# A change to a kernel

A Trainium2 kernel in raw Bass. Each change is traced through the code before it is run; then its result is given, and at the end why.

## The inputs

From the reference program:

~~~python
D_MODEL = 1024
BATCH = 1
SEQ = 256
DEPTH = 1
RET_HEADS = 4
RET_QK_DIM = 128
RET_V_DIM = 256
RET_CHUNK = 128
RET_QK_W = RET_HEADS * RET_QK_DIM
RET_V_W = RET_HEADS * RET_V_DIM
NA_HEADS = 8
NA_HEAD_DIM = 64
NA_W = NA_HEADS * NA_HEAD_DIM
GRID_W = 64
NA_WIN_ROWS = 8
NA_WIN_COLS = 16
NA_Q_BLOCK_COLS = 16
NA_K_BLOCK_COLS = 32
NA_REL_ROWS = 2 * NA_WIN_ROWS - 1
NA_REL_COLS = 2 * NA_WIN_COLS - 1
D_FF = 2816
RMS_EPS = 1e-6
ROPE_BASE = 10000.0
NEG_INF = -1e30
MIX_SPLITS = (RET_QK_W, RET_QK_W, RET_V_W, RET_V_W, NA_W, NA_W, NA_W, D_MODEL, D_MODEL)
MIX_IN_W = sum(MIX_SPLITS)
DEPTH_2 = 2
N_MIXERS = 2
N_MOBA_LAYERS = (DEPTH_2 + 1) // 2
N_DIFF_LAYERS = DEPTH_2 // 2
MOBA_HEAD_DIM = 64
MOBA_HEADS = D_MODEL // MOBA_HEAD_DIM
MOBA_BLOCK = 256
MOBA_TOPK = 3
MOBA_Q_CHUNK = 16
DIFF_HEAD_DIM = 64
DIFF_HEADS = D_MODEL // (2 * DIFF_HEAD_DIM)
DIFF_Q_BLOCK = 128
D_FF_2 = 4 * D_MODEL
ROPE_THETA = 500000.0
MOBA_ROT = MOBA_HEAD_DIM // 4
LN_EPS = 1e-5
def setup_inputs(seed=0):
    out = dict(first_inputs(seed))
    for name, value in second_inputs(seed + 1).items():
        if name != "x":
            out[name + "_2"] = value
    return out
def setup_inputs(seed=0):
    import zlib
    import numpy as np
    out = dict(_drawn_inputs(seed))
    spreads = {}
    factors = {'na_rel_bias': 8.0,
     'ffn2_post_norm': 3.357,
     'diff_lam_q1_2': 5.783,
     'diff_lam_k1_2': 4.168,
     'diff_lam_k2_2': 3.695,
     'diff_subln_g_2': 8.0}
    for name, (base, spread) in spreads.items():
        noise = np.random.default_rng([zlib.crc32(name.encode()), seed]).standard_normal(out[name].shape)
        drawn = base * np.exp(spread * noise) if base else spread * noise
        out[name] = __import__('jax').numpy.asarray(drawn.astype(out[name].dtype))
    for name, factor in factors.items():
        out[name] = (out[name] * factor).astype(out[name].dtype)
    return out
~~~

## The kernel

This version passes the check below. Parts that the changes do not touch are left out, as marked.

~~~python
from contextlib import ExitStack
import math
import numpy as np
import concourse.bass as bass
from concourse import mybir
ALU = mybir.AluOpType
ACT = mybir.ActivationFunctionType
AX = mybir.AxisListType
F32 = mybir.dt.float32
F32R = mybir.dt.float32r
U32 = mybir.dt.uint32
I32 = mybir.dt.int32
P = 128
SEQ = 256
NT = SEQ // P
D = 1024
KD = D // P
BANK = 512
D_FF = 2816
FF_B = 256
N_FF = D_FF // FF_B
# ... lines 22 to 27 left out
UNIT = 2048
RING = 6
AHEAD = 4
LEAD = 3
RET_H, RET_DK, RET_DV = 4, 128, 256
NA_H, NA_D = 8, 64
# ... lines 34 to 40 left out
ALPHA = 4.0 ** 0.25
# ... lines 42 to 61 left out
T_MLP1, T_MLP2 = 0, N_TURN
PB_MIX, PB_MOBA = 0, N_MIX
PB_DIFF = N_MIX + len(QKV_BLOCKS)
S_FFN1, S_MIX, S_FFN2, S_MOBA, S_MLP1, S_DIFF, S_MLP2 = range(7)
LAST_UNIT = {S_FFN1: U_MIX - 1, S_MIX: U_FFN2 - 1, S_FFN2: U_MOBA - 1, S_MOBA: U_MLP1 - 1, S_MLP1: U_DIFF - 1,
             S_DIFF: U_MLP2 - 1, S_MLP2: N_UNITS - 1}
# ... lines 68 to 73 stand in the diff
def quarter_bank(b, t, h):
    if b >= 1 and b - 1 in BY_UNIT:
        return 2 * t + h
# ... lines 77 to 90 stand in the diff
VEC_LOADS, VEC_LOADS_2, CONST_LOADS = 16 * 4, 16 * 3, 16 * 9
ATTENTION = [(0, [], []), (1, [], []), (2, [], []), (3, [], ["H0"]), (4, [], ["H1"]), (5, [], ["S0"]),
             (6, [], ["S1", "W0"]), (7, [], ["S2", "O0", "W1"]), (8, [], ["S3", "O1", "W2"]),
             (9, ["H2"], ["O2", "W3"])]
MOBA_SLOTS = ATTENTION + [(10, ["H3", "O3"], ["S4"]), (11, ["S5"], ["W4", "S6"]), (12, ["O4", "W5", "S7"], ["O5", "W6"]),
                          (13, ["O6", "W7"], ["O7"]), (14, [], [])]
# ... lines 97 to 108 left out
def ring_slot(u):
    return u % RING
def landed(u):
    return 32 * (u // RING + 1)
class Steps:
    def __init__(self, sem):
        self.sem, self.n = sem, 0
    def inc(self, ins):
        ins.then_inc(self.sem, 1)
        self.n += 1
    def wait(self, eng):
        eng.wait_ge(self.sem, self.n)
def two_blocks_kernel(nc, d, out):
    with ExitStack() as ctx:
        def sb(name, shape, dt=F32):
            return ctx.enter_context(nc.sbuf_tensor(name, shape, dt))
        def sem(name):
            return ctx.enter_context(nc.semaphore(name))
# ... lines 127 to 130 left out
        lo_w = at("lo_w", [P, RING, UNIT], w_base)
        hi_w = sb("hi_w", [P, RING, UNIT], F32R)
        x = sb("x", [P, NT, D])
        xT_both = sb("xT", [P, KD, 2, SEQ], F32R)
        xT_hi, xT_lo = xT_both[:, :, 0, :], xT_both[:, :, 1, :]
# ... lines 136 to 154 left out
        aff_a = sb("aff_a", [P, 4, KD])
        aff_b = sb("aff_b", [P, 4, KD])
# ... lines 157 to 162 left out
        rstd = sb("rstd", [P, NT])
# ... lines 164 to 171 left out
        shift = sb("shift", [P, NT])
# ... lines 173 to 175 left out
        bst = sb("bst", [P, NT, 2, 6])
        rel_dram = nc.dram_tensor("rel_scratch", (REL_USED * NA_H, GRID * P), F32, kind="Internal").ap()
        mod_dram = nc.dram_tensor("mod_scratch", (96, P), F32, kind="Internal").ap()
        ps = ctx.enter_context(nc.psum_tensor("ps", [P, 8 * BANK], F32))
        def bank(b, n=1):
            return ps[:, b * BANK:(b + n) * BANK]
        def part(off, n, t=None):
# ... lines 183 to 186 left out
        zt = part(2048, NT * D, NT)
# ... lines 188 to 198 left out
        bias = [part(10240, 512, NT), part(10752, 512, NT)]
# ... lines 200 to 229 left out
        quarter_f32 = [aux[:, 3072:3584], aux[:, 3584:4096]]
        sq_dump = part(0, 4 * BANK, 4)
        w_landed = [sem(f"w_landed{i}") for i in range(RING)]
        w_hi, w_lo, w_used = sem("w_hi"), sem("w_lo"), sem("w_used")
# ... lines 234 to 236 left out
        turned_hi_done, turned_lo_done = sem("turned_hi"), sem("turned_lo")
        part_done = sem("part_done")
        sq_done = sem("sq_done")
        shift_done = sem("shift_done")
        x_quarter, z_quarter = sem("x_quarter"), sem("z_quarter")
# ... lines 242 to 247 stand in the diff
        x_new = sem("x_new")
        xsq_done, rstd_x_done = sem("xsq_done"), sem("rstd_x_done")
        proj_out = sem("proj_out")
        rot_done, headT, headT_out = sem("rot_done"), sem("headT"), sem("headT_out")
        mod_landed = [sem("mod_landed0"), sem("mod_landed1")]
# ... lines 253 to 269 left out
        at_s, at_m, at_e, at_w, at_t, at_p, at_sq, at_o, at_out = (
            sem("at_" + n) for n in ("scores", "max", "exp", "weights", "weightsT", "weightsT_out", "squares",
# ... lines 272 to 275 left out
        block = ctx.enter_context(nc.Block())
        def wait_part(eng, s, t, n):
            if (t, n) == (1, 1):
                eng.wait_ge(w_used, LAST_UNIT[s] + 1)
            elif (t, n) == (1, 0) and s in BY_UNIT:
                eng.wait_ge(w_used, LAST_UNIT[s])
# ... lines 282 to 285 left out
        def tile(t):
            return slice(t * P, (t + 1) * P)
        def half_cols(h):
            return slice(h * BANK, (h + 1) * BANK)
        @block.sync
        def _(sp):
            def slot_free(u):
                if u >= RING:
                    sp.wait_ge(w_used, u + 1 - RING)
            def unit(u, src, k):
                slot_free(u)
                dst = w_raw[:, ring_slot(u), :].rearrange("p (k n) -> p k n", k=k)
                sp.dma_start(dst, src).then_inc(w_landed[ring_slot(u)], 32)
            def swiglu_in(u, w, i, half):
                slot_free(u)
                dst = w_raw[:, ring_slot(u), :].rearrange("p (k g f) -> p k g f", k=4, g=2)
                for g in range(2):
                    src = w[:, 4 * half:4 * half + 4, g, i * FF_B:(i + 1) * FF_B]
                    sp.dma_start(dst[:, :, g, :], src).then_inc(w_landed[ring_slot(u)], 16)
            def swiglu(u0, w_in, w_out):
                w_in = w_in.rearrange("(k p) (g f) -> p k g f", p=P, g=2)
                w_out = w_out.rearrange("(b k p) n -> p b k n", p=P, k=2)
                def out_unit(u, i):
# ... lines 309 to 311 left out
                    sp.dma_start(dst, src).then_inc(w_landed[ring_slot(u)], 32)
# ... lines 313 to 393 left out
            for t in range(NT):
                for h in range(2):
# ... lines 396 to 399 left out
                    sp.dma_start(out[0, tile(t), half_cols(h)], x[:, t, half_cols(h)]).then_inc(stored, 16)
            sp.wait_ge(stored, 16 * NT * 2)
        @block.tensor
        def _(pe):
            def low_ready(u):
                pe.wait_ge(w_lo, u + 1)
# ... lines 406 to 409 left out
            def in_unit(u, lhs, c0, banks, first, last, ch=None, part=False, tiles=range(NT), middle=None):
# ... lines 411 to 413 left out
                for t in tiles:
                    for k in range(4):
# ... lines 416 to 420 left out
                        mm = three(bank(banks[t]), lhs[0][:, c, tile(t)], lhs[1][:, c, tile(t)], rhi[:, k, :],
                                   rlo[:, k, :], first and k == 0, last and k == 3)
                    if t == NT - 1:
                        mm.then_inc(w_used, 1)
                    elif part:
                        mm.then_inc(part_done, 1)
            def down_part(u, h, c0, t, n, first, last):
                rhi = hi_w[:, ring_slot(u), :].rearrange("p (k n) -> p k n", k=2)
                rlo = lo_w[:, ring_slot(u), :].rearrange("p (k n) -> p k n", k=2)
                for k in range(2):
                    mm = three(bank(2 * t + n), h[0][:, h[2] + c0 + k, tile(t)], h[1][:, h[2] + c0 + k, tile(t)],
                               rhi[:, k, half_cols(n)], rlo[:, k, half_cols(n)], first and k == 0, last and k == 1)
                return mm
            def down_unit(u, h, c0, first):
                low_ready(u)
                for t in range(NT):
                    for n in range(2):
                        mm = down_part(u, h, c0, t, n, first, False)
                mm.then_inc(w_used, 1)
            def down_tail(s, units, last_T, src, lo_done=hidT_lo):
# ... lines 441 to 450 left out
                for (u, h, c0, b), n in order:
                    low_ready(u)
                    pe.wait_ge(lo_done, b + 1)
                    mm = down_part(u, h, c0, 0, n, False, u == units[-1][0])
                    if u == units[-1][0]:
                        mm.then_inc(part_done, 1)
                for u, h, c0, b in units:
                    mm = down_part(u, h, c0, 1, 0, False, u == units[-1][0])
                mm.then_inc(part_done, 1)
                for i, (u, h, c0, b) in enumerate(units):
                    down_part(u, h, c0, 1, 1, False, u == units[-1][0]).then_inc(w_used, 1)
                    if src is x and i < 2:
                        x_quarter_T(s + 1, 0, i, src)
                    if src is zt and i >= 1:
                        x_quarter_T(s + 1, 0, i - 1, src)
            def x_quarter_T(b, t, h, src):
                if b == 0:
# ... lines 468 to 477 stand in the diff
                if u <= 1:
                    pe.wait_ge(first_lo, u + 1)
                else:
                    low_ready(u)
                if by_pairs(b, t, half):
                    pe.wait_ge(xT_lo_pair, pair_no(b, t))
                elif u == 0 and t == 0:
                    pe.wait_ge(first_x, 1)
                else:
                    pe.wait_ge(xT_lo_done, entry_quarter(b, t, half))
                rhi = hi_w[:, ring_slot(u), :].rearrange("p (k n) -> p k n", k=4)
                rlo = lo_w[:, ring_slot(u), :].rearrange("p (k n) -> p k n", k=4)
                for k in range(4):
                    if u <= 1 and k == 2:
                        low_ready(u)
                        pe.wait_ge(xT_lo_done, entry_quarter(b, t, half))
                    if k == 2 and between is not None:
                        between()
                    if by_pairs(b, t, half) and k == 2:
                        pe.wait_ge(xT_lo_done, entry_quarter(b, t, half))
                    mm = three(bank(4 + 2 * block + t), xT_hi[:, 4 * half + k, tile(t)], xT_lo[:, 4 * half + k, tile(t)],
                               rhi[:, k, :], rlo[:, k, :], half == 0 and k == 0, half == 1 and k == 3)
                if t == NT - 1:
                    mm.then_inc(w_used, 1)
            def entry(u0, b, src):
                def second_tile_T():
                    x_quarter_T(b, 1, 0, src)
                    x_quarter_T(b, 1, 1, src)
                first_three = [(u0, 0, 0), (u0 + 1, 0, 1), (u0 + 2, 1, 0)]
                for u, block, half in first_three:
                    entry_unit(u, b, 0, block, half, second_tile_T if src is zt and block == 1 else None)
                    if src is x and half == 1:
# ... lines 510 to 515 stand in the diff
                        off = off0 + c * SEQ + t * P
                        mm = pe.transpose(ps[:, off:off + P], src[:, t, col0 + c * P:col0 + (c + 1) * P], ident[:, :])
                return mm
            def chunks_of(src, col0, n, off0):
                for c in range(n):
                    transposes(src, col0 + c * P, 1, off0 + c * SEQ).then_inc(chunksT, 1)
# ... lines 522 to 538 left out
            def swiglu(s, u0, b0, src, sums=None):
                def gate_up(u, b, i, half, busy=True):
                    if half == 0 and busy:
                        pair_free(b)
                    pair = 4 + 2 * (i % 2)
# ... lines 544 to 566 left out
            def mlp(s, u0, b0, t0):
                def up_turned(j):
                    u, pair = u0 + turned_up(j), 4 + 2 * (j % 2)
# ... lines 570 to 574 left out
                    whi = hi_w[:, ring_slot(u), :].rearrange("p (k f) -> p k f", k=KD)
                    wlo = lo_w[:, ring_slot(u), :].rearrange("p (k f) -> p k f", k=KD)
                    for f in range(2):
                        dst, cols = bank(pair + f), slice(f * P, (f + 1) * P)
                        for k in range(KD):
                            both = xT_both[:, k, :, :].rearrange("p s n -> p (s n)")
                            if k > 0:
                                pe.matmul(dst[:, 0:SEQ], wlo[:, k, cols], xT_hi[:, k, :], start=False, stop=False)
                            mm = pe.matmul(dst, whi[:, k, cols], both, start=k == 0, stop=k == KD - 1)
                            if k == 0:
                                pe.matmul(dst[:, 0:SEQ], wlo[:, k, cols], xT_hi[:, k, :], start=False, stop=False)
                    mm.then_inc(w_used, 1)
# ... lines 587 to 593 stand in the diff
                    pe.wait_ge(hidT_lo, b0 + 1)
                    down_unit(u0 + 4 + half, mlp_hT[0], 2 * half, half == 0)
                hidden_T(b0 + 1, 1, 4)
                for j in range(2):
                    up_turned(j)
                    pe.wait_ge(hidT_lo, b0 + 2)
# ... lines 600 to 608 left out
            def proj(u0, pb, b, half, tiles=range(NT)):
                if b >= 2 and half == 0 and 0 in tiles:
                    pe.wait_ge(proj_out, pb + b - 1)
                pair = 4 + 2 * (b % 2)
# ... lines 613 to 632 left out
            def ret_scores(h):
# ... lines 634 to 636 left out
                for m in range(NT):
                    off = (h % 2) * BANK + m * SEQ
                    mm = pe.matmul(ps[:, off:off + SEQ], kT[:, h, m * P:(m + 1) * P], qT[:, h, :],
                                   start=True, stop=True)
                mm.then_inc(ret_s, 1)
            def ret_outputs(h):
# ... lines 643 to 647 left out
                for t in range(NT):
                    for m in range(NT):
                        off = (2 + h % 2) * BANK + t * RET_DV
                        mm = pe.matmul(ps[:, off:off + RET_DV],
                                       ret_probs[h % 2][:, m * SEQ + t * P:m * SEQ + (t + 1) * P],
                                       v_nat[:, m, h * RET_DV:(h + 1) * RET_DV], start=m == 0, stop=m == NT - 1)
                mm.then_inc(ret_y, 1)
            def na_scores_of(pair):
                pe.wait_ge(headT_out, 4)
                pe.wait_ge(ret_p, RET_H)
                if pair >= 1:
                    pe.wait_ge(at_m, 2 * pair)
                for e in range(2):
                    row = slice(NA_D * e, NA_D * e + NA_D)
                    for t in range(NT):
                        off = e * BANK + t * SEQ
                        mm = pe.matmul(ps[:, off:off + SEQ], nqT[row, pair, t * P:(t + 1) * P], nkT[row, pair, :],
                                       start=True, stop=True)
                mm.then_inc(at_s, 2)
            def na_weights_T(h):
# ... lines 668 to 671 left out
                for m in range(NT):
                    for t in range(NT):
                        off = 2 * BANK + m * SEQ + t * P
                        src = na_probs[h % 2][:, t * SEQ + m * P:t * SEQ + (m + 1) * P]
                        mm = pe.transpose(ps[:, off:off + P], src, ident[:, :])
                mm.then_inc(at_t, 1)
            def na_outputs_of(pair):
# ... lines 679 to 681 left out
                for m in range(NT):
                    for e in range(2):
                        h = 2 * pair + e
                        mm = pe.matmul(ps[NA_D * e:NA_D * e + NA_D, 3 * BANK:3 * BANK + SEQ], nv[:, m, h * NA_D:(h + 1) * NA_D],
# ... lines 686 to 717 left out
            for n in range(2):
                pe.wait_ge(proj_out, PB_MIX + N_MIX - 1 + n)
                pair = 6 - 2 * n
# ... lines 721 to 741 left out
            def attention(s, u0, pb, hb, ab, ch_o, diff):
# ... lines 743 to 749 left out
                def scores(c):
# ... lines 751 to 753 left out
                    for e in range(2):
# ... lines 755 to 757 left out
                        mm = pe.matmul(ps[:, e * BANK + P:e * BANK + 3 * P], q2T[half][row, j, P:SEQ],
# ... lines 759 to 765 left out
                def weights_T(c):
# ... lines 767 to 774 left out
                    for j in range(n):
                        off = 2 * BANK + j * P
                        mm = pe.transpose(ps[:, off:off + P], src[:, j * P:(j + 1) * P], ident[:, :])
                    mm.then_inc(at_t, 1)
                def outputs(c):
# ... lines 780 to 783 left out
                    if not diff:
# ... lines 785 to 789 left out
                        for e in range(2):
                            mm = pe.matmul(ps[mine[e], off + P:off + SEQ], v2[:, 1, v_of[e]],
                                           moba_probsT[:, e * 3 * P + SEQ:(e + 1) * 3 * P], start=False, stop=True)
                        mm.then_inc(at_o, 1)
# ... lines 794 to 799 left out
                def outputs_T(pair):
                    pe.wait_ge(at_out, 2 * pair + 2)
                    pe.wait_ge(at_norm, NORMED[pair])
# ... lines 803 to 814 left out
                def last_quarter(n, t, c):
# ... lines 816 to 818 left out
                    for k in range(c, c + 2):
                        if t == 0:
                            pe.wait_ge(ch_lo, ch_o + 4 + k + 1)
                        mm = three(bank(4 + n + 2 * t), xT_hi[:, 4 + k, tile(t)], xT_lo[:, 4 + k, tile(t)],
# ... lines 823 to 829 left out
                for slot, between, events in DIFF_SLOTS if diff else MOBA_SLOTS:
# ... lines 831 to 845 left out
                    elif slot == 14:
                        low_ready(u0 + 14)
                        last_quarter(0, 0, 0)
                        low_ready(u0 + 15)
                        last_quarter(1, 0, 0)
                        last_quarter(0, 0, 2).then_inc(part_done, 1)
                        last_quarter(1, 0, 2).then_inc(part_done, 1)
# ... lines 853 to 860 stand in the diff
                        if not diff:
                            modulation_rows()
                        else:
                            quadrant_sums(PIECES_A, N_PIECE - PIECES_A, 3)
                    if slot == 5 and diff:
                        modulation_rows_2()
            attention(S_MOBA, U_MOBA, PB_MOBA, 4, NA_H, CH_MOBA_O, False)
            mlp(S_MLP1, U_MLP1, B_MLP1, T_MLP1)
            attention(S_DIFF, U_DIFF, PB_DIFF, 8, NA_H + 8, CH_DIFF_O, True)
            mlp(S_MLP2, U_MLP2, B_MLP2, T_MLP2)
        @block.scalar
        def _(act):
            def split_hi(u):
                if u >= N_UNITS:
                    return
                act.wait_ge(w_landed[ring_slot(u)], landed(u))
                act.activation(hi_w[:, ring_slot(u), :], w_raw[:, ring_slot(u), :], ACT.Copy).then_inc(w_hi, 1)
            def split_hi_half(u, h):
                cols = slice(h * UNIT // 2, (h + 1) * UNIT // 2)
                act.wait_ge(w_landed[ring_slot(u)], landed(u))
                ins = act.activation(hi_w[:, ring_slot(u), cols], w_raw[:, ring_slot(u), cols], ACT.Copy)
                if h == 1:
                    ins.then_inc(w_hi, 1)
            def chunk_his(first, n, off, dst, dst0, scale=None):
                for k in range(n):
                    act.wait_ge(chunksT, first + (k | 1) + 1 - (CH_RET + KD if first >= CH_DIFF_O else CH_RET))
                    src = ps[:, off(k):off(k) + SEQ]
                    act.activation(dst[:, dst0 + k, :], src, ACT.Copy,
                                   scale=1.0 if scale is None else scale[:, k:k + 1]).then_inc(ch_act, 1)
            def quarter_out(b, t, h, scale, offset=None):
                n = entry_quarter(b, t, h)
                act.wait_ge(xT_done, n)
                if n > 2:
                    act.wait_ge(xT_lo_done, n - 2)
                for c in range(4):
                    k = 4 * h + c
                    src = bank(quarter_bank(b, t, h))[:, c * P:(c + 1) * P]
                    dst = quarter_f32[quarter_buffer(b, t, h)][:, c * P:(c + 1) * P]
                    if offset is None:
                        ins = act.activation(dst, src, ACT.Copy, scale=scale[:, k:k + 1])
                    else:
                        ins = act.activation(dst, src, ACT.Identity, scale=scale[:, k:k + 1], bias=offset[:, k:k + 1])
# ... lines 903 to 908 stand in the diff
            def normalise(s, t):
                act.wait_ge(shift_done, 2 * (s - S_MOBA) + t + 1)
                for h in range(2):
                    z = zt[:, t, half_cols(h)]
                    act.activation(z, z, ACT.Identity, scale=rstd[:, t:t + 1], bias=shift[:, t:t + 1])\
                       .then_inc(z_quarter, 1)
# ... lines 915 to 917 left out
            def x_squares(s, t):
                if s >= 0:
                    act.wait_ge(x_quarter, quarter(s, t, 1))
                act.activation(zt[:, t, :], x[:, t, :], ACT.Square, accum_out=sq_x[:, t:t + 1]).then_inc(xsq_done, 1)
            def after_rms(s, next_unit, scale, offset=None):
# ... lines 923 to 927 left out
                quarter_out(b, 0, 0, scale, offset)
                quarter_out(b, 0, 1, scale, offset)
                out_squares(s, 1, 1)
                if offset is None:
                    x_squares(s, 0)
                quarter_out(b, 1, 0, scale, offset)
                quarter_out(b, 1, 1, scale, offset)
                if offset is None:
                    x_squares(s, 1)
                split_hi(next_unit + 3)
            def after_ln(s, next_unit):
# ... lines 939 to 946 stand in the diff
                quarter_out(b, 1, 0, scale, offset)
                quarter_out(b, 1, 1, scale, offset)
                split_hi(next_unit + 3)
            def small_vectors():
                act.wait_ge(small_in, 2)
                act.activation(dk[:, 1, :], dk[:, 0, :], ACT.Exp, scale=-1.0).then_inc(small_exp, 1)
                act.activation(lam[:, 2:4], lam[:, 0:2], ACT.Exp).then_inc(small_exp, 1)
            def swiglu(u0, b0, n, between=None):
                def activation(b, i):
                    act.wait_ge(w_used, u0 + 2 if i == 0 else u0 + 3 * i + 1 + (i == N_FF - 1) * -1)
                    if i >= 1:
                        act.wait_ge(hid_done, b)
                    for t in range(NT):
                        pair = 4 + 2 * (i % 2)
                        ins = act.activation(act_s[:, t, 0:FF_B], ps[:, (pair + t) * BANK:(pair + t) * BANK + FF_B],
                                             ACT.Silu, scale=rstd_x[:, t:t + 1])
                    ins.then_inc(act_done, 1)
                def hidden_hi(b, i):
                    act.wait_ge(hidT, b + 1)
                    off = (4 + 2 * (i % 2)) * BANK
                    hi, _, c0 = ffn_hT[i % 3]
# ... lines 968 to 987 left out
                next_unit = u0 + 3 * N_FF
# ... lines 989 to 994 left out
            def mlp(u0, b0, t0):
                def activation(b, i):
                    act.wait_ge(w_used, u0 + 2 if i == 0 else u0 + 4 * i)
                    if i >= 1:
                        act.wait_ge(hid_done, b)
                    pair = 4 + 2 * (i % 2)
                    act.activation(act_s, bank(pair, 2).rearrange("p (t n) -> p t n", t=NT), ACT.Relu)\
                       .then_inc(act_done, 1)
                def hidden_hi(b, i):
                    act.wait_ge(hidT, b + 1)
                    pair = 4 + 2 * (i % 2)
                    hi, _, c0 = mlp_hT[i % 2]
                    act.activation(hi[:, c0:c0 + 4, :], bank(pair, 2).rearrange("p (c n) -> p c n", c=4),
                                   ACT.Copy).then_inc(hidT_hi, 1)
                def low_part(j):
                    act.wait_ge(w_used, u0 + turned_up(j) + 1)
                    if j >= 1:
                        act.wait_ge(up_sum, t0 + j)
                    pair = bank(4 + 2 * (j % 2), 2).rearrange("p (f s n) -> p f s n", f=2, s=2)
                    act.activation(turned_lo, pair[:, :, 1, :], ACT.Copy).then_inc(up_low, 1)
                def turned_hi(j):
                    act.wait_ge(up_sq, t0 + j + 1)
                    hi, _, c0 = turned_hT[j % 4]
                    act.activation(hi[:, c0:c0 + 2, :], turned_sq, ACT.Copy).then_inc(turned_hi_done, 1)
# ... lines 1019 to 1092 left out
            for slot in range(2 * N_MIX):
# ... lines 1094 to 1126 left out
                if 0 <= slot - 19 < NA_H and slot % 2 == 1:
                    pair = (slot - 19) // 2
# ... lines 1129 to 1275 left out
            act.wait_ge(shift_done, NT * (S_MLP2 - S_MOBA) + 1)
            z = zt[:, 0, half_cols(1)]
            act.activation(z, z, ACT.Identity, scale=rstd[:, 0:1], bias=shift[:, 0:1]).then_inc(side_normed, 1)
            root_of(S_MLP2, 1)
        @block.vector
        def _(vec):
            steps = Steps(vec_step)
            def then(ins):
                steps.inc(ins)
                steps.wait(vec)
            def split_lo(u):
                if u >= N_UNITS:
                    return
                vec.wait_ge(w_hi, u + 1)
                vec.tensor_tensor(lo_w[:, ring_slot(u), :], w_raw[:, ring_slot(u), :], hi_w[:, ring_slot(u), :].bitcast(F32),
                                  ALU.subtract).then_inc(w_lo, 1)
            def split_lo_half(u, h):
                cols = slice(h * UNIT // 2, (h + 1) * UNIT // 2)
                vec.wait_ge(w_hi, u + 1)
                ins = vec.tensor_tensor(lo_w[:, ring_slot(u), cols], w_raw[:, ring_slot(u), cols],
                                        hi_w[:, ring_slot(u), cols].bitcast(F32), ALU.subtract)
                if h == 0:
                    steps.inc(ins)
                else:
                    steps.wait(vec)
                    ins.then_inc(w_lo, 1)
            def chunk_los(first, n, off, hi, lo, dst0, scale=None):
                for k in range(n):
                    vec.wait_ge(ch_act, first + (k | 1) + 1)
                    src = ps[:, off(k):off(k) + SEQ]
                    h = hi[:, dst0 + k, :].bitcast(F32)
                    if scale is None:
                        ins = vec.tensor_tensor(lo[:, dst0 + k, :], src, h, ALU.subtract)
                    else:
# ... lines 1310 to 1315 stand in the diff
                if by_pairs(b, t, h):
                    vec.wait_ge(xT_pair, pair_no(b, t))
                    then(vec.tensor_copy(hi[:, 0:2, :], src[:, 0:2, :]))
                    vec.tensor_tensor(lo[:, 0:2, :], src[:, 0:2, :], hi[:, 0:2, :].bitcast(F32), ALU.subtract)\
                       .then_inc(xT_lo_pair, 1)
                    hi, lo, src = hi[:, 2:4, :], lo[:, 2:4, :], src[:, 2:4, :]
                vec.wait_ge(xT_out, entry_quarter(b, t, h))
                then(vec.tensor_copy(hi, src))
                vec.tensor_tensor(lo, src, hi.bitcast(F32), ALU.subtract).then_inc(xT_lo_done, 1)
            def rsqrt(dst, src, n, scale, eps):
# ... lines 1326 to 1352 left out
            def rms_part(s, row, weight, t, n):
                vec.wait_ge(sq_done, quarter(s, t, n))
# ... lines 1355 to 1368 left out
            def after_rms(s, next_unit, row, weight):
# ... lines 1370 to 1376 left out
                quarter_split(b, 0, 1)
                rms_part(s, row, weight, 1, 1)
                rms_finish(s, 1)
                quarter_split(b, 1, 0)
                quarter_split(b, 1, 1)
                if b in RMS_STAGES:
                    x_factor(s + 2)
                split_lo(next_unit + 3)
            def ln_gated(s, t, h):
                wait_part(vec, s, t, h)
                if (t, h) == (0, 0):
# ... lines 1388 to 1399 stand in the diff
                vec.wait_ge(var_done, NT * ROOTED.index(s) + t + 1)
                steps.inc(vec.tensor_scalar(half_var[:, t:t + 1], moments[:, t, 1:2], -0.5, -0.5 * LN_EPS, ALU.mult, ALU.add))
            def ln_rstd(s, t):
                y, h = newton[:, 2, 3:4], newton[:, 3, 3:4]
                vec.wait_ge(root_done, NT * ROOTED.index(s) + t + 1)
                then(vec.reciprocal(y, root[:, t:t + 1]))
                then(vec.scalar_tensor_tensor(out=h, in0=y, scalar=y, in1=half_var[:, t:t + 1], op0=ALU.mult, op1=ALU.mult))
                then(vec.scalar_tensor_tensor(out=rstd[:, t:t + 1], in0=h, scalar=1.5, in1=y, op0=ALU.add, op1=ALU.mult))
            def ln_part(s, t, h):
                ln_gated(s, t, h)
                ln_moments(t, h)
            def ln_finish(t):
                v = newton[:, 0, 3:4]
                steps.wait(vec)
                then(vec.bn_aggr(moments[:, t, :], bst[:, t, :, :].rearrange("p c n -> p (c n)")))
                then(vec.tensor_scalar(v, moments[:, t, 1:2], 1.0 / K2, LN_EPS / K2, ALU.mult, ALU.add))
                rsqrt_of(rstd[:, t:t + 1], v)
            def ln_shift(t):
                vec.scalar_tensor_tensor(out=shift[:, t:t + 1], in0=moments[:, t, 0:1], scalar=-1.0,
                                         in1=rstd[:, t:t + 1], op0=ALU.mult, op1=ALU.mult).then_inc(shift_done, 1)
            def after_ln(s, next_unit):
                b = s + 1
                ln_part(s, 0, 0)
                ln_part(s, 0, 1)
# ... lines 1424 to 1443 stand in the diff
                then(vec.tensor_tensor(x[:, t, :], zt[:, t, :], row_g, ALU.mult))
                vec.tensor_tensor(x[:, t, :], x[:, t, :], row_b, ALU.add).then_inc(x_new, 1)
            def finish():
                def centred(t, h):
                    z = zt[:, t, half_cols(h)]
                    steps.inc(vec.scalar_tensor_tensor(out=z, in0=z, scalar=moments[:, t, 0:1], in1=row_g[:, half_cols(h)],
                                                       op0=ALU.subtract, op1=ALU.mult))
                def shifted(t, h):
                    steps.wait(vec)
                    vec.scalar_tensor_tensor(out=x[:, t, half_cols(h)], in0=zt[:, t, half_cols(h)], scalar=rstd[:, t:t + 1],
                                             in1=row_b[:, half_cols(h)], op0=ALU.mult, op1=ALU.add).then_inc(x_fin, 1)
# ... lines 1455 to 1465 left out
            def hidden_lo(b, i, chunks, h):
                hi, lo, c0 = h
                vec.wait_ge(hidT_hi, b + 1)
                src = ps[:, (4 + 2 * (i % 2)) * BANK:(4 + 2 * (i % 2)) * BANK + chunks * SEQ]
                vec.tensor_tensor(lo[:, c0:c0 + chunks, :], src.rearrange("p (c n) -> p c n", c=chunks),
                                  hi[:, c0:c0 + chunks, :].bitcast(F32), ALU.subtract).then_inc(hidT_lo, 1)
            def piece_half(p, half, buf):
                vec.wait_ge(mod_landed[half], 16 * p + 16)
                acc = piece_acc[:, 0, :]
                for k in range(4):
# ... lines 1476 to 1481 left out
                    else:
                        vec.wait_ge(mod_step, KD * p + c)
                        ins = vec.scalar_tensor_tensor(out=acc, in0=row, scalar=c_act[:, c:c + 1], in1=acc,
# ... lines 1485 to 1491 left out
            def mod_columns(n, b, c0, cols):
                vec.wait_ge(mod_sums, n)
                for g in range(4):
                    rows = slice(32 * g, 32 * g + 32)
                    src = ps[rows, b * BANK:b * BANK + 4 * cols].rearrange("p (c g) -> p c g", g=4)[:, :, g]
                    ins = vec.tensor_tensor(mod_cols[rows, c0:c0 + cols], src, adab_cols[rows, c0:c0 + cols], ALU.add)
                then(ins)
            def swiglu(u0, b0, first, p0, n_pieces, between=None, sums=None):
                def product(b, i):
# ... lines 1501 to 1503 left out
                    for t in range(NT):
                        off = (4 + 2 * (i % 2) + t) * BANK + FF_B
                        ins = vec.scalar_tensor_tensor(out=hid[:, t, 0:FF_B], in0=ps[:, off:off + FF_B],
# ... lines 1507 to 1533 left out
                next_unit = u0 + 3 * N_FF
# ... lines 1535 to 1546 left out
            def mlp(u0, b0, t0, s_before, p0=None):
# ... lines 1548 to 1552 left out
                def turned_square(j):
                    pair = bank(4 + 2 * (j % 2), 2).rearrange("p (f s n) -> p f s n", f=2, s=2)
# ... lines 1555 to 1559 left out
                def turned_low(j):
                    hi, lo, c0 = turned_hT[j % 4]
# ... lines 1562 to 1653 left out
            hi, lo = xT_hi[:, :, tile(0)], xT_lo[:, :, tile(0)]
# ... lines 1655 to 1658 left out
            def low_half(u, h):
                cols = slice(h * UNIT // 2, (h + 1) * UNIT // 2)
# ... lines 1661 to 1690 left out
            for slot in range(2 * N_MIX):
# ... lines 1692 to 1717 left out
                if slot in (2, 4):
# ... lines 1719 to 1722 left out
                    for t in range(NT):
# ... lines 1724 to 1732 left out
                        ins = vec.tensor_tensor(b, tm[2], tm[3], ALU.add)
# ... lines 1734 to 1771 left out
                if 0 <= slot - 19 < NA_H and slot % 2 == 1:
                    pair = (slot - 19) // 2
# ... lines 1774 to 1807 left out
            def attention(u0, pb, hb, ab, ch_o, diff):
# ... lines 1809 to 1843 left out
                def combine(c):
# ... lines 1845 to 1852 left out
                    for t, cols in enumerate([slice(0, P), slice(P, 3 * P)]):
                        ins = vec.scalar_tensor_tensor(out=probs_w[:, cols], in0=probs[c % 2][:, 3 * P:6 * P][:, cols],
# ... lines 1855 to 1857 left out
                def shares(c):
# ... lines 1859 to 1863 left out
                    for t, cols in enumerate([slice(0, P), slice(P, 3 * P)]):
                        n = (t + 1) * P
                        ins = vec.tensor_tensor(both[:, :, cols], both[:, :, cols],
# ... lines 1867 to 2127 left out
~~~

## The check

Each version is built for the chip and then run in the instruction-level simulator with its race detector on. The run must end, and the outputs must be finite and agree with the reference within bounds. A version can fail by a data race, a semaphore race, a deadlock, NaN or inf, wrong values, a read of memory that it has not written, or a refusal by the build. The simulator fills memory that was never written with NaN and refuses most reads of bytes that still belong to an earlier tile.

## Change 1, to the kernel above

~~~diff
--- before.py
+++ after.py
@@ -68,6 +68,7 @@
 CH_NA, CH_RET, CH_MERGED, CH_MOBA_O, CH_DIFF_O = 0, 4, 12, 20, 28
 RMS_STAGES, LN_STAGES = (S_FFN1, S_MIX, S_FFN2), (S_MOBA, S_MLP1, S_DIFF)
 BY_UNIT = (S_MIX, S_MOBA, S_DIFF)
+LATE = (S_MLP1, S_MLP2)
 ROOTED = (S_MOBA, S_MLP1, S_DIFF, S_MLP2)
 PARTS_BEFORE = {S_FFN1: 0, S_MIX: 3, S_FFN2: 5, S_MOBA: 8, S_MLP1: 10, S_DIFF: 13, S_MLP2: 15}
 OUT_BANK = {S_FFN1: 0, S_MIX: 4, S_FFN2: 0, S_MOBA: 4, S_MLP1: 0, S_DIFF: 4, S_MLP2: 0}
@@ -77,14 +78,16 @@
     return (6, 7, 0, 1)[2 * t + h]
 def first_chunk(c):
     return (quarter_bank(0, 0, 0), 5)[c // 2] * BANK + c % 2 * P
+def chunk_bank(b, t, h, c):
+    return 2 if b in LATE and (t, h) == (0, 0) and c >= 2 else quarter_bank(b, t, h)
 def quarter(b, t, h):
     return 4 * b + 2 * t + h + 1
 def entry_quarter(b, t, h):
     return quarter(b, t, h) if b else 2 * h + t + 1
 def by_pairs(b, t, h):
-    return h == 0 and (1 <= b and t == 0 or b > S_MOBA)
+    return h == 0 and (1 <= b and t == 0 or b == S_DIFF)
 def pair_no(b, t):
-    return b if b <= S_MOBA else 2 * b + t - S_MOBA - 1
+    return b + (b > S_DIFF) + t
 def quarter_buffer(b, t, h):
     return h if b else t
 C_F1, C_MIX, C_F2, C_C, C_LNG, C_LNB = 0, 8, 16, 24, 32, 64
@@ -242,6 +245,8 @@
         xT_done, xT_out, xT_lo_done = sem("xT_done"), sem("xT_out"), sem("xT_lo_done")
         var_done, root_done = sem("var_done"), sem("root_done")
         xT_pair, xT_lo_pair = sem("xT_pair"), sem("xT_lo_pair")
+        z_half, xT_half = sem("z_half"), sem("xT_half")
+        xT_hi_pair, xT_hi_done = sem("xT_hi_pair"), sem("xT_hi_done")
         norm_in, norm_root = sem("norm_in"), sem("norm_root")
         chunksT = sem("chunksT")
         ch_act, ch_lo = sem("ch_act"), sem("ch_lo")
@@ -468,10 +473,15 @@
                     pe.wait_ge(ld_x[t], 16)
                 elif b - 1 in RMS_STAGES:
                     pe.wait_ge(x_quarter, quarter(b - 1, t, h))
+                elif b in LATE and (t, h) == (0, 0):
+                    pe.wait_ge(z_half, LATE.index(b) + 1)
                 else:
                     pe.wait_ge(z_quarter, quarter(b - 1 - S_MOBA, t, h))
                 for c in range(4):
-                    off = first_chunk(c) if (b, t, h) == (0, 0, 0) else quarter_bank(b, t, h) * BANK + c * P
+                    if b in LATE and (t, h, c) == (0, 0, 2):
+                        mm.then_inc(xT_half, 1)
+                        pe.wait_ge(z_quarter, quarter(b - 1 - S_MOBA, t, h))
+                    off = first_chunk(c) if (b, t, h) == (0, 0, 0) else chunk_bank(b, t, h, c) * BANK + c * P
                     mm = pe.transpose(ps[:, off:off + P], src[:, t, (4 * h + c) * P:(4 * h + c + 1) * P], ident[:, :])
                 mm.then_inc(xT_done, 1)
             def entry_unit(u, b, t, block, half, between=None):
@@ -510,6 +520,53 @@
                         second_tile_T()
                 for u, block, half in first_three:
                     entry_unit(u, b, 1, block, half)
+            def late_entry(u0, b):
+                n = LATE.index(b)
+                def weights(u):
+                    return [w[:, ring_slot(u), :].rearrange("p (k n) -> p k n", k=4) for w in (hi_w, lo_w)]
+                def x_high(u, block, half, t, ks, parts=(0, 1)):
+                    for k in ks:
+                        for part in parts:
+                            mm = pe.matmul(bank(4 + 2 * block + t), xT_hi[:, 4 * half + k, tile(t)], weights(u)[part][:, k, :],
+                                           start=half == 0 and k == 0 and part == 0, stop=False)
+                    return mm
+                def x_low(u, block, half, t, ks):
+                    for k in ks:
+                        mm = pe.matmul(bank(4 + 2 * block + t), xT_lo[:, 4 * half + k, tile(t)], weights(u)[0][:, k, :],
+                                       start=False, stop=half == 1 and k == 3)
+                    return mm
+                low_ready(u0)
+                pe.wait_ge(xT_hi_pair, n + 1)
+                x_high(u0, 0, 0, 0, (0, 1))
+                pe.wait_ge(xT_lo_pair, pair_no(b, 0))
+                x_low(u0, 0, 0, 0, (0, 1))
+                x_quarter_T(b, 0, 1, zt)
+                pe.wait_ge(xT_hi_done, 4 * n + 1)
+                x_high(u0, 0, 0, 0, (2, 3))
+                pe.wait_ge(xT_lo_done, quarter(b, 0, 0))
+                x_low(u0, 0, 0, 0, (2, 3))
+                pe.wait_ge(w_hi, u0 + 3)
+                x_high(u0 + 2, 1, 0, 0, range(4), (0,))
+                x_low(u0 + 2, 1, 0, 0, range(4))
+                low_ready(u0 + 1)
+                pe.wait_ge(xT_hi_done, 4 * n + 2)
+                x_high(u0 + 1, 0, 1, 0, range(4))
+                pe.wait_ge(xT_lo_done, quarter(b, 0, 1))
+                x_low(u0 + 1, 0, 1, 0, (0, 1))
+                x_quarter_T(b, 1, 0, zt)
+                x_low(u0 + 1, 0, 1, 0, (2, 3))
+                x_quarter_T(b, 1, 1, zt)
+                low_ready(u0 + 2)
+                x_high(u0 + 2, 1, 0, 0, range(4), (1,))
+                pe.wait_ge(xT_hi_done, 4 * n + 3)
+                x_high(u0, 0, 0, 1, range(4))
+                pe.wait_ge(xT_lo_done, quarter(b, 1, 0))
+                x_low(u0, 0, 0, 1, range(4)).then_inc(w_used, 1)
+                pe.wait_ge(xT_lo_done, quarter(b, 1, 1))
+                x_high(u0 + 1, 0, 1, 1, range(4))
+                x_low(u0 + 1, 0, 1, 1, range(4)).then_inc(w_used, 1)
+                x_high(u0 + 2, 1, 0, 1, range(4))
+                x_low(u0 + 2, 1, 0, 1, range(4)).then_inc(w_used, 1)
             def transposes(src, col0, n, off0):
                 for c in range(n):
                     for t in range(NT):
@@ -587,7 +644,7 @@
                 def down_turned(j):
                     pe.wait_ge(turned_lo_done, t0 + j + 1)
                     down_unit(u0 + turned_down(j), turned_hT[j % 4], 0, False)
-                entry(u0, s, zt)
+                late_entry(u0, s)
                 hidden_T(b0, 0, 4)
                 in_unit(u0 + 3, xT, 4, [6, 7], False, True)
                 for half in range(2):
@@ -853,8 +910,7 @@
                         for n in range(2):
                             last_quarter(n, 1, 0)
                             last_quarter(n, 1, 2).then_inc(w_used, 1)
-                        for h in range(2):
-                            x_quarter_T(s + 1, 0, h, zt)
+                        x_quarter_T(s + 1, 0, 0, zt)
                     for event in events:
                         do[event[0]](int(event[1:]))
                     if slot == 3:
@@ -903,6 +959,18 @@
                     if by_pairs(b, t, h) and c == 1:
                         ins.then_inc(xT_pair, 1)
                 ins.then_inc(xT_out, 1)
+            def late_pair(b, pair):
+                scale, offset = aff_a[:, b - S_MOBA, :], aff_b[:, b - S_MOBA, :]
+                if pair == 0:
+                    act.wait_ge(xT_half, LATE.index(b) + 1)
+                    act.wait_ge(xT_lo_done, quarter(b, 0, 0) - 2)
+                else:
+                    act.wait_ge(xT_done, quarter(b, 0, 0))
+                for c in (2 * pair, 2 * pair + 1):
+                    src = bank(chunk_bank(b, 0, 0, c))[:, c * P:(c + 1) * P]
+                    dst = quarter_f32[quarter_buffer(b, 0, 0)][:, c * P:(c + 1) * P]
+                    ins = act.activation(dst, src, ACT.Identity, scale=scale[:, c:c + 1], bias=offset[:, c:c + 1])
+                ins.then_inc(xT_out if pair else xT_pair, 1)
             def root_of(s, t):
                 act.wait_ge(var_done, NT * ROOTED.index(s) + t + 1)
                 act.activation(root[:, t:t + 1], moments[:, t, 1:2], ACT.Sqrt, bias=ln_eps[:, 0:1]).then_inc(root_done, 1)
@@ -939,8 +1007,19 @@
                 b = s + 1
                 scale, offset = aff_a[:, b - S_MOBA, :], aff_b[:, b - S_MOBA, :]
                 root_of(s, 0)
-                normalise(s, 0)
-                quarter_out(b, 0, 0, scale, offset)
+                if b in LATE:
+                    act.wait_ge(shift_done, 2 * (s - S_MOBA) + 1)
+                    for i in range(2):
+                        z = zt[:, 0, i * SEQ:(i + 1) * SEQ]
+                        act.activation(z, z, ACT.Identity, scale=rstd[:, 0:1], bias=shift[:, 0:1])\
+                           .then_inc(z_quarter if i else z_half, 1)
+                    late_pair(b, 0)
+                    z = zt[:, 0, half_cols(1)]
+                    act.activation(z, z, ACT.Identity, scale=rstd[:, 0:1], bias=shift[:, 0:1]).then_inc(z_quarter, 1)
+                    late_pair(b, 1)
+                else:
+                    normalise(s, 0)
+                    quarter_out(b, 0, 0, scale, offset)
                 quarter_out(b, 0, 1, scale, offset)
                 root_of(s, 1)
                 normalise(s, 1)
@@ -1310,6 +1389,19 @@
                         ins = vec.scalar_tensor_tensor(out=lo[:, dst0 + k, :], in0=src, scalar=scale[:, k:k + 1],
                                                        in1=h, op0=ALU.mult, op1=ALU.subtract)
                     ins.then_inc(ch_lo, 1)
+            def late_split(b, t, h, pair=None):
+                cols = slice(0, 4) if pair is None else slice(2 * pair, 2 * pair + 2)
+                src = quarter_f32[quarter_buffer(b, t, h)].rearrange("p (c n) -> p c n", c=4)[:, cols, :]
+                hi, lo = (x_part[:, 4 * h:4 * h + 4, tile(t)][:, cols, :] for x_part in (xT_hi, xT_lo))
+                if pair == 0:
+                    n, high, low = LATE.index(b) + 1, xT_hi_pair, xT_lo_pair
+                    vec.wait_ge(xT_pair, pair_no(b, 0))
+                else:
+                    n, high, low = 4 * LATE.index(b) + 2 * t + h + 1, xT_hi_done, xT_lo_done
+                    vec.wait_ge(xT_out, quarter(b, t, h))
+                vec.tensor_copy(hi, src).then_inc(high, 1)
+                vec.wait_ge(high, n)
+                vec.tensor_tensor(lo, src, hi.bitcast(F32), ALU.subtract).then_inc(low, 1)
             def quarter_split(b, t, h):
                 src = quarter_f32[quarter_buffer(b, t, h)].rearrange("p (c n) -> p c n", c=4)
                 hi, lo = xT_hi[:, 4 * h:4 * h + 4, tile(t)], xT_lo[:, 4 * h:4 * h + 4, tile(t)]
@@ -1388,12 +1480,17 @@
                     vec.wait_ge(ld_row, 16 * 3 * (s - S_MOBA + 2))
                 z = zt[:, t, half_cols(h)]
                 steps.inc(vec.tensor_tensor(z, out_part(s, t, h), row_a[:, half_cols(h)], ALU.mult))
-            def ln_moments(t, h):
+            def ln_summed(t, h):
                 z = zt[:, t, half_cols(h)]
                 steps.wait(vec)
-                then(vec.scalar_tensor_tensor(out=z, in0=x[:, t, half_cols(h)], scalar=ALPHA, in1=z, op0=ALU.mult,
-                                              op1=ALU.add))
-                steps.inc(vec.bn_stats(bst[:, t, h, :], z))
+                steps.inc(vec.scalar_tensor_tensor(out=z, in0=x[:, t, half_cols(h)], scalar=ALPHA, in1=z, op0=ALU.mult,
+                                                   op1=ALU.add))
+            def ln_stats(t, h):
+                steps.wait(vec)
+                steps.inc(vec.bn_stats(bst[:, t, h, :], zt[:, t, half_cols(h)]))
+            def ln_moments(t, h):
+                ln_summed(t, h)
+                ln_stats(t, h)
             def ln_variance(s, t):
                 steps.wait(vec)
                 vec.bn_aggr(moments[:, t, :], bst[:, t, :, :].rearrange("p c n -> p (c n)")).then_inc(var_done, 1)
@@ -1424,20 +1521,34 @@
                 ln_variance(s, 0)
                 ln_rstd(s, 0)
                 ln_shift(0)
-                if s == S_MLP1:
+                if b in LATE:
+                    ln_gated(s, 1, 0)
+                    ln_summed(1, 0)
+                    late_split(b, 0, 0, 0)
+                    ln_stats(1, 0)
+                    late_split(b, 0, 0, 1)
+                    ln_gated(s, 1, 1)
+                    ln_moments(1, 1)
+                    ln_variance(s, 1)
+                    late_split(b, 0, 1)
+                    ln_rstd(s, 1)
+                    ln_shift(1)
+                    if s == S_DIFF:
+                        split_lo_half(next_unit + 2, 1)
+                    late_split(b, 1, 0)
+                    late_split(b, 1, 1)
+                else:
                     split_lo(next_unit + 2)
-                ln_part(s, 1, 0)
-                quarter_split(b, 0, 0)
-                ln_gated(s, 1, 1)
-                quarter_split(b, 0, 1)
-                if s == S_DIFF:
-                    split_lo_half(next_unit + 2, 1)
-                ln_moments(1, 1)
-                ln_variance(s, 1)
-                ln_rstd(s, 1)
-                ln_shift(1)
-                quarter_split(b, 1, 0)
-                quarter_split(b, 1, 1)
+                    ln_part(s, 1, 0)
+                    quarter_split(b, 0, 0)
+                    ln_gated(s, 1, 1)
+                    quarter_split(b, 0, 1)
+                    ln_moments(1, 1)
+                    ln_variance(s, 1)
+                    ln_rstd(s, 1)
+                    ln_shift(1)
+                    quarter_split(b, 1, 0)
+                    quarter_split(b, 1, 1)
                 split_lo(next_unit + 3)
             def x_update(s, t):
                 vec.wait_ge(z_quarter, quarter(s - S_MOBA, t, 1))
~~~

### Trace

1. Hunks in order.
 - Constants: `LATE = (S_MLP1, S_MLP2)` = (4, 6). `chunk_bank` sends chunks 2 and 3 of quarter (0,0) of late stages to bank 2. `by_pairs` and `pair_no` are renumbered.
 - Semaphores: `z_half`, `xT_half`, `xT_hi_pair`, `xT_hi_done`.
 - `x_quarter_T`: split waits, and an `xT_half` increment on chunk 1.
 - PE: `late_entry` replaces `entry` in `mlp`. Slot 14 of `attention` now transposes only h=0.
 - ACT: `late_pair`, and a new branch in `after_ln`.
 - Vector: `late_split`, `ln_moments` cut into `ln_summed` and `ln_stats`, and a new `after_ln` branch.

2. Pair numbering. Does every pair wait match a count? True cases of `by_pairs`: b=1..6 with t=0, plus b=5 with t=1. `pair_no` = `b + (b > S_DIFF) + t` gives 1,2,3,4 for b=1..4, 5 and 6 for b=5, and 7 for b=6. Increments of `xT_pair`: one per true case in `quarter_out`, and one in `late_pair(b, 0)` for b=4 and b=6. The sequence is 1..7 in the same order, and `xT_lo_pair` runs likewise through `quarter_split` and `late_split(...,0)`. For (4,1,0) and (6,1,0) `by_pairs` is false, so `quarter_out` adds none. The counts agree.

3. Quarter counts. `z_quarter`: in the late branch i=0 raises `z_half`, i=1 raises `z_quarter`, the second half raises it, and `normalise(s, 1)` raises it twice: four per stage, as `quarter(s-3,t,h)` expects. For s=3, `x_quarter_T(4,0,0)` waits `z_half` 1, then `z_quarter` 1; h=1 waits 2. For s=5 the values are 2, 9 and 10. `xT_out`: `late_pair(b,1)` plus three `quarter_out`, four. `xT_lo_done`: pair 1 plus three, four. `xT_hi_done`: values 4i+1..4i+4 in the order (0,0),(0,1),(1,0),(1,1), and PE waits 4n+1, 4n+2, 4n+3. `xT_hi_pair` waits n+1. All match.

4. `x_quarter_T` body. At c==2 `mm` is the c=1 transpose, so `xT_half` means both chunks of bank 0 are written. Banks for b=4 or 6 (b-1 in `BY_UNIT`): 0, 1, 2, 3 for the quarters; chunks 2 and 3 land in bank 2 columns 256..511. `late_pair` reads through the same `chunk_bank`, so ACT reads bank 0 while PE writes bank 2: no shared bank. ACT's in-place write of `zt[:,0,256:512]` overlaps only PE's read of columns 0..255, which are disjoint bytes.

5. Does the earlier use of bank 2 meet a former user? In attention, bank 2 holds `weights_T`. The readers lie on ACT ahead of `after_ln`. The chunk 2 transpose waits `z_quarter`, raised by ACT after `shift_done`, raised by Vector after its earlier instructions; ACT and Vector are strict FIFO per the Trainium skill's TensorE page. PE's own writes there are earlier in order. Later, `x_quarter_T(b,1,0)` overwrites all of bank 2. PE has by then passed `xT_lo_done` at `quarter(b,0,1)`, which Vector raises after `xT_out` at `quarter(b,0,1)`, raised by ACT after `late_pair(b,1)`. Bank 2 is drained.

6. Banks 4..7 against the attention output. `last_quarter` writes `bank(4 + n + 2 * t)`, so (0,0)=4, (0,1)=5, (1,0)=6, (1,1)=7. `late_entry` writes `bank(4 + 2 * block + t)`. Bank 4: Vector read it before `shift_done`, hence before `z_half`. Bank 6 at `x_high(u0 + 2, 1, 0, 0, range(4), (0,))`: is Vector's `ln_gated(s, 1, 0)` over? PE has passed `xT_lo_done` at `quarter(b,0,0)`, which comes from `late_split(b,0,0,1)`; before that Vector ran `ln_summed(1,0)`, whose `steps.wait` covers the gated read. Bank 6 is free. Bank 5 is written after `xT_hi_done` 4n+3, long after its reader. Bank 7 is written after `xT_lo_done` at `quarter(b,1,1)`, which lies beyond `ln_gated(s,1,1)`. No collision appears.

7. Accumulation. Bank 4: start at u0, k=0, part 0; the rest has start False; the last write is `x_low(u0+1,...,(2,3))` with stop at k=3. Bank 6: start at k=0 of part 0, then low x, then part 1 with start False, and `in_unit(u0+3, ..., False, True)` continues it. Banks 5 and 7: one start each. The three products are hi·hi, hi·lo and lo·hi, as in the passing arithmetic. Open groups sit in different banks, so no `first_mm` clears another's bits, which the Trainium skill's PSUM page warns of.

8. Operands ready? u0: `low_ready(u0)`. u0+2 high only: `w_hi` >= u0+3. u0+1: `low_ready`. u0+2 low part: `low_ready(u0 + 2)` before parts `(1,)`. For S_DIFF the second half of that split is now after `ln_shift(1)`; the first half's call is in a left-out line, as before. For S_MOBA the old code split u0+2 nowhere in `after_ln` (`if s == S_MLP1`), so a left-out line does it; the new `else` is reached only by S_MLP1 among `LN_STAGES`, so nothing is lost. Tile 1: `x_high(u0+1)` and `x_high(u0+2)` follow `xT_lo_done` at `quarter(b,1,1)`, which implies all high parts.

9. Deadlock. Could the engines wait in a ring? Vector: `ln_gated(s,1,0)` needs `w_used` LAST_UNIT[s], raised in slot 14 before the transposes. Pair 0 needs `xT_pair`, from ACT, from `xT_half`, from `z_half`: all issued. Pair 1 needs `xT_done`, from `z_quarter`: issued by ACT before `late_pair(b,0)`. `ln_variance(s,1)` precedes `late_split(b,0,1)`, which needs `quarter_out(b,0,1)`, from `x_quarter_T(b,0,1)`, which PE issues after `xT_lo_pair`. ACT `root_of(s,1)` follows `quarter_out(b,0,1)` and `ln_rstd` follows `late_split`. PE's (1,0) transposes wait `z_quarter`, from `normalise(s,1)`, after `ln_shift(1)`; PE's earlier wait `quarter(b,0,1)` is met before `ln_rstd`. PE's `low_ready(u0+2)` for S_DIFF follows `x_quarter_T(b,1,1)`, and Vector's split depends on neither. The chain has no cycle.

10. Buffer reuse. `late_pair(b,0)` waits `xT_lo_done` at `quarter(b,0,0)-2` = `quarter(b-1,1,0)`, the last reader of `quarter_f32[0]`. `quarter_out(b,1,0)` waits `quarter(b,0,0)`, the second pair's low; pair 0 came earlier on Vector. `late_split` waits `high` between the copy and the subtraction, so Vector's read-after-write is fenced. `xT` quarters are overwritten only after PE's `last_quarter` reads, since matmuls complete in order ahead of `xT_half`.

11. Ring and later users. `w_used` rises three times, in order u0, u0+1, u0+2, each after both tiles of its unit. ACT's `activation` wait `u0 + 2` means banks 4 and 5 are final. `down_unit` into banks 0..3 comes after PE's wait on `quarter(b,1,1)`, so ACT is done there. `part` as a loop variable is local to `x_high`. The steps split is sound: `ln_stats` and `ln_variance` both begin with `steps.wait`.

12. Weighing. No fault was found. The riskiest access is the early write of bank 6 while attention's tile 1 output is being drained there; it is closed by `pe.wait_ge(xT_lo_done, quarter(b, 0, 0))` behind `ln_summed(1, 0)`. The residual risk lies in left-out lines, such as events of `DIFF_SLOTS` and the placing of the first half splits. The forecast is a pass.

Verdict before the run: it passes the check (chance of passing: 86 in 100).

### Result

The version passed the check. It also gave the right result on a Trainium2 chip.

## Why change 1 passed

A near version deadlocked:

~~~text
DeadlockException: Deadlock detected!
simulate(): machine quiescent with 38 timeline(s) still parked — deadlock:
  core 0 I-10270: parked on SemWait { wait: SyncWait { sync_type: semaphore, id: 129, ant_name: Some("xT_pair"), wait_mode: sem_ge_imm, wait_value: Some(7), wait_reg: None }, receive_overhead_ns: 7 }
  core 0 I-11061: parked on SemWait { wait: SyncWait { sync_type: semaphore, id: 140, ant_name: Some("x_new"), wait_mode: sem_ge_imm, wait_value: Some(4), wait_reg: None }, receive_overhead_ns: 8 }
[cut]
~~~

From that version to this one:

~~~diff
--- before.py
+++ after.py
@@ -86,7 +86,7 @@
     return quarter(b, t, h) if b else 2 * h + t + 1
 def by_pairs(b, t, h):
-    return h == 0 and (1 <= b and t == 0 or b > S_MOBA)
+    return h == 0 and (1 <= b and t == 0 or b == S_DIFF)
 def pair_no(b, t):
-    return b if b <= S_MOBA else 2 * b + t - S_MOBA - 1
+    return b + (b > S_DIFF) + t
 def quarter_buffer(b, t, h):
     return h if b else t
~~~

The code's rule decides this: a counted wait such as `wait_ge` lets its engine go on only once the semaphore has reached the number waited for; a number that the raises never reach parks the engine for good. The change stops splitting quarter (b,1,0) of the late stages by pairs. `late_split(b, 1, 0)` with no pair neither waits on `xT_pair` nor raises `xT_lo_pair`.

Here `by_pairs` ends in `b == S_DIFF`, and `b + (b > S_DIFF) + t` gives 1 to 4 for b=1 to 4, 5 and 6 for b=5, and 7 for b=6. Both semaphores get exactly those raises.

The near version kept `b > S_MOBA`, with S_MOBA = 3, and the old numbers: 4 and 5 for b=4, 6 and 7 for b=5, 8 and 9 for b=6. `quarter_out(4, 1, 0)` still raised `xT_pair` to 5, but `xT_lo_pair` stayed at 4, and `quarter_split(5, 0, 0)` brought it only to 5. `entry_unit` for b=5, t=0 waits for 6, so the tensor queue stops before the second tile's transposes.

The message shows `xT_pair` awaited at 7. Under the old numbers only `quarter_split(5, 1, 0)` waits for that; its raise needs those transposes. The tensor engine's own parked line is cut, so its place is likely rather than shown. The `x_new` wait of 4 is likely downstream. In the kernel before the change `quarter_split` raised `xT_lo_pair` for (4,1,0), which protected the old numbers.

The trace in hindsight. The forecast was right. Step 2 decided it: it listed the true cases of `by_pairs`, computed 1 to 7, and matched them to the raises of both semaphores, which is exactly where the near version broke. Step 12 named bank 6 as the riskiest access; that is closed as said, since `ln_summed(1, 0)` waits out the gated read before `late_split(b, 0, 0, 1)`. Steps 5 and 8 rested partly on left-out lines, namely the readers of bank 2 in attention and the other splits of unit u0+2. The pass settles both for the simulator, and the separate chip run gave the right result.

To carry over. When a change moves some stages from a shared split routine to one that raises a counted semaphore less often, list every raise and every awaited number of that semaphore across all stages, including later stages that still use the old routine.
